# Two hybrid layers of attention, recurrence, state-space mixing and MLPs

A Trainium2 kernel in raw Bass, and a series of changes to it. Each change is traced through the code, then its result is given.

The sync engine streams weight chunks into four slots of `raw`; ScalarE writes a high part `whi`, VectorE the remainder `wlo`, both `LEAD = 4` chunks ahead, and TensorE multiplies them into two alternating `acc` buffers. Layer 1 runs attention, a gated recurrence and a convolution (`sc_conv_w`) as side work one tile behind the projections; layer 2 does the same with indexed attention and a state-space round, and each layer ends in an MLP of four groups. GpSimd loads gates and bias, and in layer 2 stages operands for TensorE in `xs_st`, `v_st`, `xt_st` and `col_st`. Every engine has its own program, and order between engines comes only from counted semaphores; loop indices are `At` objects, a constant base plus register terms, and `least()` returns the base alone.

## The inputs

The reference program's inputs, by name, type and shape:

~~~text
x: float32 [1, 256, 2048]
norm_mix_g: float32 [1, 2048]
w_in: float32 [1, 2048, 14336]
gate_b: float32 [1, 6144]
rel_table: float32 [32, 8]
w_attn_o: float32 [1, 1024, 2048]
lru_conv_w: float32 [1, 4, 1024]
lru_conv_b: float32 [1, 1024]
lru_wa: float32 [1, 8, 128, 128]
lru_ba: float32 [1, 1024]
lru_wx: float32 [1, 8, 128, 128]
lru_bx: float32 [1, 1024]
lru_lambda: float32 [1, 1024]
w_lru_o: float32 [1, 1024, 2048]
sc_conv_w: float32 [1, 3, 1024]
w_sc_o: float32 [1, 1024, 2048]
w_out: float32 [1, 2048, 2048]
norm_mlp_g: float32 [1, 2048]
w_mlp_up: float32 [1, 2048, 8192]
w_mlp_down: float32 [1, 8192, 2048]
final_g: float32 [2048]
g_mix_2: float32 [1, 2048]
w_in_2: float32 [1, 2048, 5728]
conv_w_2: float32 [1, 4, 1536]
conv_b_2: float32 [1, 1536]
dt_bias_2: float32 [1, 16]
a_log_2: float32 [1, 16]
d_skip_2: float32 [1, 16]
g_ssd_2: float32 [1, 1024]
g_q_2: float32 [1, 128]
g_k_2: float32 [1, 128]
g_kidx_2: float32 [1, 64]
w_out_2: float32 [1, 2048, 2048]
g_mlp_2: float32 [1, 2048]
w_up_2: float32 [1, 2048, 8192]
w_down_2: float32 [1, 8192, 2048]
~~~

## The kernel

This version passes the check below. Parts that the changes do not touch are left out, as marked.

~~~python
from contextlib import ExitStack
from types import SimpleNamespace
import numpy as np
import concourse.bass as bass
from concourse import mybir
F32 = mybir.dt.float32
F32R = mybir.dt.float32r
ALU = mybir.AluOpType
ACT = mybir.ActivationFunctionType
AX_X = mybir.AxisListType.X
ds = bass.ds
P = 128
T = 256
D = 2048
DT = D // P
KC = 8
CW = KC * P
NSLOT = 4
LEAD = 4
HEADS = 8
FF_GROUPS = 4
EPS = 1e-6
NEG = -1e30
TAKEN = -3e38
QK_SCALE = float(P) ** -0.5
# ... lines 26 to 28 left out
Y_CHUNKS = 16 * 9
OUT_CHUNKS = 32
MLP_CHUNKS = FF_GROUPS * 64
L2_UNITS = 1 + 4 + 4 + 8 + 12 + 16
B_Y = L1_CHUNKS
# ... lines 34 to 38 left out
CHUNKS = B_MLP2 + MLP_CHUNKS
A_Y = 64
# ... lines 41 to 45 left out
PARAMS = {}
# ... lines 47 to 55 left out
N_PARAMS = _at
DT_ROW = 96
WI_COL = 64
class At:
    def __init__(self, base, *terms):
        self.base, self.terms = base, terms
    def plus(self, k):
        return At(self.base + k, *self.terms)
    def times(self, k):
        return At(self.base * k, *[(i, s * k) for i, s in self.terms])
    def value(self, k=0):
        v = self.base + k
        for i, s in self.terms:
            v = i * s + v
        return v
    def mod(self, n):
        assert all(s % n == 0 for _, s in self.terms)
        return self.base % n
    def div(self, n):
        assert all(s % n == 0 for _, s in self.terms)
        return At(self.base // n, *[(i, s // n) for i, s in self.terms])
    def least(self):
        return self.base
class Steps:
    def __init__(self, eng, sem, per, rnd):
        self.eng, self.sem, self.per, self.rnd, self.k = eng, sem, per, rnd, 0
    def step(self, ins):
        ins.then_inc(self.sem, 1)
        self.k += 1
        assert self.k <= self.per
    def wait(self, k=None, eng=None):
        (eng or self.eng).wait_ge(self.sem, self.rnd.times(self.per).value(self.k if k is None else k))
def program(nc, x, stream, gates, params, consts, onehot, table, bias_scratch, out):
    with ExitStack() as ctx:
# ... lines 90 to 99 left out
        def psum(name):
            return ctx.enter_context(nc.psum_tensor(name, [P, 512], F32))[:, :]
# ... lines 102 to 135 left out
        L = sb("L", 384)[0]
# ... lines 137 to 144 left out
        U = take("bias", HEADS * T).rearrange("p (h t) -> p h t", t=T)
# ... lines 146 to 177 left out
        pS, pT, pV, pO, pG, pN = (psum(n) for n in ("pS", "pT", "pV", "pO", "pG", "pN"))
        names = """staged xs_staged x_landed x_landed2 par_landed cst_landed oh_landed tab_landed pads
            hi_done lo_done mm_done evacuated
            a_hi_ready a_ready sq_ready sq_added sq_zeroed stat_ready var_ready std_ready r_steps r_final x2_dve
            setup_act setup_dve sp_dve sp_act bias_ps bias_copied causal_landed bias_in
            scores_ready logits_ready nmax_ready probs_exp den_inv probs_ready probs_transposed pt_copied
            v_transposed v_copied pv_done attn_hi attn_ready
            lru_dve lru_act lru_pe sc_dve sc_act ev_aux gate_th mix_dve mix_hi mix_ready
            up_dve hid_hi hid_ready fin_act
            sm_pe sm_act sm_dve sm_dma cleared nh_sq nh_ready vt_pe vt_act idx_pe idx_relu idx_dve topk
            conv_dve conv_act xt_pe xt_act cb_pe cb_act ssd_bc ssd_em ssd_w ssd_m ssd_y ssd_dve ssd_z ssd_sq
            gn_dve gn_hi gn_ready out_landed""".split()
        s = SimpleNamespace(**{n: ctx.enter_context(nc.semaphore(n)) for n in names})
        landed = [ctx.enter_context(nc.semaphore(f"landed{k}")) for k in range(NSLOT)]
        wg_landed = [ctx.enter_context(nc.semaphore(f"wg_landed{k}")) for k in range(2)]
        bias_out = [ctx.enter_context(nc.semaphore(f"bias_out{k}")) for k in range(2)]
        def pcol(name, k=0):
            o = PARAMS[name]
            return par[:, ds(k.value(o), 1)] if isinstance(k, At) else par[:, o + k:o + k + 1]
        def apart(eng):
            eng.nop(nofuse=True)
        def tile(buf, m):
            return buf[:, ds(m.value(), 1), :].rearrange("p a t -> p (a t)")
        def lagged(eng, body):
            body(At(0), False)
            body(At(1), True)
            with eng.Fori(0, 3) as i:
                body(At(2, (i, 2)), True)
                body(At(3, (i, 2)), True)
        R = slice(DT_ROW, DT_ROW + 16)
        block = ctx.enter_context(nc.Block())
        @block.sync
        def _(sp):
            def load(c, slot):
                sp.dma_start(raw[:, slot, :], stream[ds(c, 1)].rearrange("a p c -> (a p) c")).then_inc(landed[slot], 16)
            sp.dma_start(par, params).then_inc(s.par_landed, 16)
            sp.dma_start(xT[:, 0:8, :], x[:, 0:8, :]).then_inc(s.x_landed, 16)
            load(0, 0)
            sp.dma_start(xT[:, 8:16, :], x[:, 8:16, :]).then_inc(s.x_landed2, 16)
            for c in range(1, NSLOT):
                load(c, c)
            sp.dma_start(cst, consts[:, 0:384]).then_inc(s.cst_landed, 16)
            sp.dma_start(oh[0:33, :], onehot).then_inc(s.oh_landed, 16)
            sp.dma_start(tab[0:33, :], table).then_inc(s.tab_landed, 16)
            whole = CHUNKS // NSLOT
            with sp.Fori(1, whole) as i:
                for k in range(NSLOT):
                    sp.wait_ge(s.lo_done, i * NSLOT + (k - NSLOT + 1))
                    load(i * NSLOT + k, k)
            for c in range(whole * NSLOT, CHUNKS):
                sp.wait_ge(s.lo_done, c - NSLOT + 1)
                load(c, c % NSLOT)
        @block.gpsimd
        def _(pool):
            for k in range(2):
                nc.gpsimd.memset(l1[k].xr, 0.0)
                nc.gpsimd.memset(l1[k].cx, 0.0)
            nc.gpsimd.memset(sqacc.rearrange("p k t -> p (k t)"), 0.0).then_inc(s.pads, 1)
            for h in range(HEADS):
                pool.wait_ge(s.bias_copied, h + 1)
                pool.dma_start(bias_scratch[h, 0:P * 512].rearrange("(p c) -> p c", p=P),
                               brow[:, h % 2, :]).then_inc(bias_out[h % 2], 16)
            for k in range(2):
                pool.wait_ge(bias_out[k], 16 * HEADS // 2)
            for h in range(HEADS):
                pool.dma_start(U[:, h, :], bias_scratch[h, 128:128 + P * 511].rearrange("(p c) -> p c", c=511)[:, 0:T])\
                    .then_inc(s.bias_in, 16)
            for k in range(2):
                pool.dma_start(wg[:, k, :], gates[:, T * k:T * k + T]).then_inc(wg_landed[k], 16)
            with pool.Fori(1, 4) as i:
                for k in range(2):
                    pool.wait_ge(s.lru_pe, i * 2 + (k - 1))
                    pool.dma_start(wg[:, k, :], gates[:, ds(i * (2 * T) + T * k, T)]).then_inc(wg_landed[k], 16)
            pool.wait_ge(s.evacuated, A_MLP1)
            pool.dma_start(causal, consts[:, 384:768]).then_inc(s.causal_landed, 16)
            nc.gpsimd.memset(kibd, 0.0)
            nc.gpsimd.memset(dtA.rearrange("p k t -> p (k t)"), 0.0)
            nc.gpsimd.memset(score, 0.0)
            nc.gpsimd.memset(cbuf, 0.0).then_inc(s.cleared, 1)
            COPY = nc.gpsimd.tensor_copy
            def stage_xs(i):
                pool.wait_ge(s.conv_dve, i.times(5).value(25))
                if i.least() > 0:
                    pool.wait_ge(s.xs_staged, i.value())
                    pool.wait_ge(s.xt_pe, i.value())
                apart(pool)
                COPY(xs_st, tile(xs, i)).then_inc(s.xs_staged, 1)
            stage_xs(At(0))
            with pool.Fori(0, 7) as i:
                stage_xs(At(1, (i, 1)))
            def stage_round(t):
                g, h = t.mod(2), t.div(2)
                if t.least() > 0:
                    pool.wait_ge(s.staged, t.value())
                    pool.wait_ge(s.pv_done, t.value(8))
                    pool.wait_ge(s.ssd_y, t.value())
                apart(pool)
                COPY(v_st, tile(vtk, h))
                COPY(xt_st.rearrange("p (s c) -> p s c", s=2), xtok[:, :, ds(h.times(128).value(512 * g), 128)])
                COPY(col_st, ident[:, ds(h.times(2).value(8 * g + DT_ROW), 2)]).then_inc(s.staged, 1)
            pool.wait_ge(s.vt_act, 4)
            pool.wait_ge(s.xt_act, 8)
            stage_round(At(0))
            stage_round(At(1))
            with pool.Fori(0, 3) as i:
                stage_round(At(2, (i, 2)))
                stage_round(At(3, (i, 2)))
        @block.scalar
        def _(act):
            A = nc.scalar.activation
            def prep(c):
                c = c.plus(LEAD)
                if c.least() >= CHUNKS:
                    return
                slot = c.mod(NSLOT)
                act.wait_ge(landed[slot], c.div(NSLOT).times(16).value(16))
                if c.least() >= NSLOT:
                    act.wait_ge(s.mm_done, c.value(1 - NSLOT))
                A(whi[:, slot, :], raw[:, slot, :], ACT.Copy).then_inc(s.hi_done, 1)
# ... lines 297 to 299 left out
            def norm_in(stage, m, gain, a):
                n = m.plus(16 * stage)
                if a is not None:
                    act.wait_ge(s.evacuated, a.value(1))
                    apart(act)
                A(tile(a_hi, m), tile(xT, m), ACT.Copy, scale=pcol(gain, m)).then_inc(s.a_hi_ready, 1)
                square_buffer(n)
                apart(act)
                A(sq[:, n.mod(2), :], tile(xT, m), ACT.Square).then_inc(s.sq_ready, 1)
            def std(n, rows=P):
                act.wait_ge(s.var_ready, n.value(1))
                A(rn[0:rows, 1, :], rn[0:rows, 0, :], ACT.Sqrt).then_inc(s.std_ready, 1)
# ... lines 312 to 325 left out
            def attn_hi(n, dst):
                act.wait_ge(s.pv_done, n.value(1))
                apart(act)
                A(dst, pO[:, 0:T], ACT.Copy).then_inc(s.attn_hi, 1)
            def side1(j, t):
# ... lines 331 to 335 left out
                if j == 2:
                    act.wait_ge(s.lru_pe, t.value(1))
                    apart(act)
                    lru.step(A(wk[:, 1, :], pG[:, 0:T], ACT.Tanh, bias=ba2[:, ds(t.value(), 1)], scale=0.5))
                    lru.step(A(wk[:, 2, :], pG[:, T:2 * T], ACT.Tanh, bias=bx2[:, ds(t.value(), 1)], scale=0.5))
# ... lines 341 to 349 left out
                if j == 5:
                    lru.k = 5
                    lru_d.wait(7)
                    lru.step(A(wk[:, 5, :], wk[:, 6, :], ACT.Sqrt))
                if j == 6:
                    lru.k = 6
                    lru_d.wait(10)
                    lru_d.wait(11)
                    lru.step(A(wk[:, 5, :], wk[:, 1, :], ACT.Tanh))
                if j == 7:
                    lru.k = 7
                    Steps(act, s.sc_dve, 5, t).wait(4)
                    apart(act)
                    A(tile(br[:, 2, 0], t), wk[:, 8, :], ACT.Copy).then_inc(s.sc_act, 1)
                    lru_d.wait(14)
                    apart(act)
                    lru.step(A(tile(br[:, 1, 0], t), wk[:, 7, :], ACT.Copy))
            act.wait_ge(s.par_landed, 16)
            act.wait_ge(s.x_landed, 16)
            for m in range(DT):
                if m == 8:
                    act.wait_ge(s.x_landed2, 16)
                norm_in(0, At(m), "g_mix1", None)
                if m in (5, 7, 9, 11):
                    prep(At((m - 5) // 2 - LEAD))
            A(ba2, par[:, PARAMS["lru_ba"]:PARAMS["lru_ba"] + 8], ACT.Copy, scale=0.5)
            A(bx2, par[:, PARAMS["lru_bx"]:PARAMS["lru_bx"] + 8], ACT.Copy, scale=0.5)
            A(gb2, par[:, PARAMS["gate_b"]:PARAMS["gate_b"] + 48], ACT.Copy, scale=0.5)
            A(convh, par[:, PARAMS["conv_w"]:PARAMS["conv_w"] + 60], ACT.Copy, scale=0.5)
            A(a_exp, pcol("a_log"), ACT.Exp).then_inc(s.setup_act, 1)
            act.wait_ge(s.setup_act, 1)
            act.wait_ge(s.sp_dve, 2)
            A(rn[:, 1, 0:8], rn[:, 0, 0:8], ACT.Exp).then_inc(s.sp_act, 1)
            for h in range(HEADS):
# ... lines 384 to 387 left out
            def tile1(i, side):
                for j in range(8):
                    c = i.times(16).plus(2 * j)
                    prep(c)
                    if i.base == 0 and j == 0:
                        std(At(0))
                    if side:
                        side1(j, i.plus(-1))
                    prep(c.plus(1))
            lagged(act, tile1)
            def mix(q, side):
                for h in range(2):
                    c = q.times(36).plus(B_Y + 18 * h)
                    for j in range(6):
                        prep(c.plus(2 * j))
                        if side and h == 0:
                            side1(j, At(7))
                        prep(c.plus(2 * j + 1))
                        act.wait_ge(s.evacuated, q.times(24).plus(A_Y + 12 * h + j).value(1))
                        apart(act)
                        b = q.times(4).plus(2 * h + j // 3 + 16 * (j % 3))
                        A(gth[:, j, :], gth[:, j, :], ACT.Tanh, bias=gb2[:, ds(b.value(), 1)], scale=0.5).then_inc(s.gate_th, 1)
                    if side and h == 0:
                        side1(6, At(7))
                        side1(7, At(7))
                    for k in range(2):
                        m = q.times(4).plus(2 * h + k)
                        for n in range(3):
                            prep(c.plus(12 + 3 * k + n))
                        act.wait_ge(s.mix_dve, m.times(2).value(2))
                        apart(act)
                        A(tile(b_hi, m), t2, ACT.Copy, scale=0.5).then_inc(s.mix_hi, 1)
            mix(At(0), True)
            with act.Fori(1, 4) as q:
                mix(At(0, (q, 1)), False)
            def out_tiles(b, a, stage, gain):
                with act.Fori(0, 8) as i:
                    for k in range(2):
                        c = At(b + 2 * k, (i, 4))
                        prep(c)
                        prep(c.plus(1))
                        norm_in(stage, At(k, (i, 2)), gain, At(a + k, (i, 2)))
            out_tiles(B_OUT1, A_OUT1, 1, "g_mlp1")
            def mlp(b, a, layer, norm):
                for g in range(FF_GROUPS):
                    def up(m):
                        n = m.plus(64 * layer + 16 * g)
                        c = m.times(2).plus(b + 64 * g)
                        prep(c)
                        if g == 0 and m.base == 0 and not m.terms:
                            std(At(norm))
                        prep(c.plus(1))
                        act.wait_ge(s.up_dve, n.times(2).value(2))
                        apart(act)
                        A(tile(b_hi, m), t2, ACT.Copy).then_inc(s.hid_hi, 1)
                    def down(m):
                        c = m.times(2).plus(b + 64 * g + 32)
                        prep(c)
                        prep(c.plus(1))
                        if g == FF_GROUPS - 1:
                            e = m.plus(a + 32 * g + 16)
                            if layer == 0:
                                fin1(m, e)
                            else:
                                act.wait_ge(s.evacuated, e.value(1))
                                act.dma_start(out[:, ds(m.value(), 1), :].rearrange("p a t -> p (a t)"), tile(xT, m)).then_inc(s.out_landed, 16)
                    up(At(0))
                    up(At(1))
                    with act.Fori(1, 8) as j:
                        up(At(0, (j, 2)))
                        up(At(1, (j, 2)))
                    with act.Fori(0, 7) as j:
                        down(At(0, (j, 2)))
                        down(At(1, (j, 2)))
                    down(At(14))
                    down(At(15))
            def fin1(m, e):
                act.wait_ge(s.evacuated, e.value(1))
                act.wait_ge(s.sq_added, m.value(32))
                apart(act)
                A(sq[:, 0, :], tile(xT, m), ACT.Square)
                A(tile(xT, m), tile(xT, m), ACT.Copy, scale=pcol("final_g", m)).then_inc(s.fin_act, 1)
                act.wait_ge(s.fin_act, m.value(1))
                apart(act)
                A(tile(a_hi, m), tile(xT, m), ACT.Copy, scale=pcol("g_mix2", m)).then_inc(s.a_hi_ready, 1)
                A(sq[:, 1, :], tile(xT, m), ACT.Square).then_inc(s.sq_ready, 1)
# ... lines 474 to 484 left out
            for k in range(4):
# ... lines 486 to 488 left out
                if k == 0:
                    act.wait_ge(s.sp_dve, 16 + 2)
                    A(rn[R, 1, :], rn[R, 0, :], ACT.Exp).then_inc(s.sp_act, 1)
                    act.wait_ge(s.sm_pe, 1)
# ... lines 493 to 500 left out
                std(At(4 + k), 64 if k == 0 else P)
                if k == 1:
                    act.wait_ge(s.nh_ready, 1)
                    act.wait_ge(s.cleared, 1)
                    act.dma_start(kibd[64:128, T:2 * T], kibd[0:64, 0:T]).then_inc(s.sm_dma, 16)
                head_sq(At(1 + k), qraw[:, (1 + k) % 2, :], At(A_L2 + 1 + k))
            def v_copy(n):
                act.wait_ge(s.vt_pe, n.value(1))
                A(tile(vtk, n), pV[:, 0:T], ACT.Copy).then_inc(s.vt_act, 1)
            for k in range(4):
                c = At(B_L2 + 10 + 2 * k)
                prep(c)
                prep(c.plus(1))
                if k == 0:
                    std(At(8))
                v_copy(At(k))
            def idx_relu(n):
                act.wait_ge(s.idx_pe, n.value(1))
                if n.least() > 0:
                    act.wait_ge(s.idx_dve, n.times(4).value())
                A(wk[:, 0, :], pT[:, 0:T], ACT.Relu)
                A(wk[:, 1:3, :].rearrange("p k t -> p (k t)"), pS[:, 0:2 * T], ACT.Relu).then_inc(s.idx_relu, 1)
            def tile_qi(i, side):
                c = i.times(2).plus(B_L2 + 18)
                prep(c)
                if side:
                    idx_relu(i.plus(-1))
                prep(c.plus(1))
# ... lines 529 to 532 left out
            for n in range(4):
# ... lines 534 to 538 left out
                conv_tanh(At(n))
            def xs_copy(n):
                act.wait_ge(s.xt_pe, n.value(1))
                apart(act)
                A(xtok[:, :, ds(n.times(128).value(), 128)], pV[:, 0:T].rearrange("p (s c) -> p s c", s=2), ACT.Copy)\
                    .then_inc(s.xt_act, 1)
            def tile_xs(i, side):
                c = i.times(2).plus(B_L2 + 42)
                prep(c)
                if side:
                    xs_copy(i.plus(-1))
                else:
                    act.wait_ge(s.cb_pe, 1)
# ... lines 552 to 556 left out
            W = wk[:, 2:5, :].rearrange("p k t -> p (k t)")
            def ssd_exp(t):
                act.wait_ge(s.ssd_em, t.value(1))
                apart(act)
                for h in range(2):
                    n = t.div(2).times(2).plus(8 * t.mod(2) + h)
# ... lines 563 to 568 left out
            def side2(j, t):
                n = t.plus(8)
                if j == 0:
                    attn_exp(n)
                if j == 1:
                    ssd_exp(t)
                if j == 2:
                    attn_pt(n)
                if j == 3:
                    attn_hi(n, tile(b_hi, n))
                    act.wait_ge(s.ssd_dve, t.times(4).value(3))
                    apart(act)
                    A(sq[:, 1, :], tile(yz, t.div(2).plus(4 * t.mod(2))), ACT.Square).then_inc(s.ssd_sq, 1)
            def tile_qz(i, side):
                c = i.times(4).plus(B_L2 + 58)
                for j in range(4):
                    prep(c.plus(j))
                    if not side and j == 0:
                        xs_copy(At(7))
                    if side and j < 3:
                        side2(j, i.plus(-1))
                    if j == 1:
                        head_sq(i.plus(5), qraw[:, i.mod(2), :], i.times(2).plus(A_L2 + 29))
                    if j == 3:
                        std(i.plus(9))
                        if side:
                            side2(3, i.plus(-1))
            lagged(act, tile_qz)
            for j in range(4):
                side2(j, At(7))
            for g in range(2):
# ... lines 600 to 607 left out
        def _(dve):
            V = nc.vector
            STT, TT, TS = V.scalar_tensor_tensor, V.tensor_tensor, V.tensor_scalar
            MUL, ADD, SUB, MAX, MIN = ALU.mult, ALU.add, ALU.subtract, ALU.max, ALU.min
            def prep(c):
                c = c.plus(LEAD)
                if c.least() >= CHUNKS:
                    return
                slot = c.mod(NSLOT)
                dve.wait_ge(s.hi_done, c.value(1))
                TT(wlo[:, slot, :], raw[:, slot, :], whi[:, slot, :].bitcast(F32), SUB).then_inc(s.lo_done, 1)
# ... lines 619 to 632 left out
            def rsqrt(n, scale, dst, rows=P, src=None):
                st = Steps(dve, s.r_steps, 5, n)
                v, y, w = rn[0:rows, 0, :], rn[0:rows, 2, :], rn[0:rows, 1, :]
                if src is None:
                    dve.wait_ge(s.stat_ready, n.value(1))
                    src = pN[0:rows, 0:T]
                TS(v, src, scale, EPS, MUL, ADD).then_inc(s.var_ready, 1)
                dve.wait_ge(s.std_ready, n.value(1))
                st.step(V.reciprocal(y, w))
                st.wait()
                st.step(TT(w, v, y, MUL))
                st.wait()
                st.step(TT(w, w, y, MUL))
                st.wait()
                st.step(TS(w, w, -0.5, 1.5, MUL, ADD))
                st.wait()
                st.step(TT(dst, w, y, MUL))
                st.wait()
# ... lines 651 to 680 left out
            def attn_logits(n, b0, b1):
# ... lines 682 to 687 left out
                V.tensor_reduce(nmx[:, 0:1], L[:, 0:128], AX_X, MAX, negate=True)
                V.tensor_reduce(nmx[:, 1:2], L[:, 128:384], AX_X, MAX, negate=True).then_inc(s.nmax_ready, 1)
            def attn_norm(n):
                dve.wait_ge(s.probs_exp, n.value(1))
# ... lines 692 to 757 left out
            for m in range(DT):
                norm_lo(0, At(m), "g_mix1")
                if m in (5, 7, 9, 11):
                    prep(At((m - 5) // 2 - LEAD))
            TS(nlam, par[:, PARAMS["lam"]:PARAMS["lam"] + 8], -1.0, None, MUL).then_inc(s.sp_dve, 1)
            softplus(m4sp, nlam, 0, lambda k: rn[:, k, 0:8])
            TS(m4sp, m4sp, -4.0, None, MUL).then_inc(s.setup_dve, 1)
# ... lines 765 to 787 left out
            def mix(q, side):
                for h in range(2):
                    c = q.times(36).plus(B_Y + 18 * h)
                    a = q.times(24).plus(A_Y + 12 * h)
                    for j in range(6):
                        prep(c.plus(2 * j))
                        if side and h == 0:
                            side1(j, At(7), 1)
                        evac(c.plus(2 * j + 1), a.plus(j), gth[:, j, :])
                        prep(c.plus(2 * j + 1))
                    if side and h == 0:
                        side1(6, At(7), 1)
                        side1(7, At(7), 1)
                    for k in range(2):
                        m = q.times(4).plus(2 * h + k)
                        st = Steps(dve, s.mix_dve, 2, m)
                        dve.wait_ge(s.gate_th, q.times(12).plus(6 * h + 3 * k + 3).value())
                        for n, g in enumerate((0, 2, 1)):
                            cn, an = c.plus(12 + 3 * k + n), a.plus(6 + 3 * k + n)
                            prep(cn)
                            acc_wait(cn)
                            dst = (t1, t2, t1)[n]
                            STT(dst, gth[:, 3 * k + g, :], 1.0, acc[an.mod(2)][:, 0:T], ADD, MUL).then_inc(s.evacuated, 1)
                            if n:
                                dve.wait_ge(s.evacuated, an.value(1))
                                st.step(TT(t2, t1, t2, ADD))
                                st.wait()
                        dve.wait_ge(s.mix_hi, m.value(1))
                        STT(tile(b_lo, m), t2, 0.5, tile(b_hi, m).bitcast(F32), MUL, SUB).then_inc(s.mix_ready, 1)
                        dve.wait_ge(s.mix_ready, m.value(1))
# ... lines 818 to 834 left out
            def mlp(b, a, layer, norm):
                for g in range(FF_GROUPS):
                    def up(m):
# ... lines 838 to 840 left out
                        prep(c)
                        if g == 0 and m.base == 0 and not m.terms:
                            rsqrt(At(norm), 1.0 / D, rB)
                            clear_sums(2 if layer == 0 else 5)
# ... lines 845 to 851 left out
                    def down(m):
                        c, e = m.times(2).plus(b + 64 * g + 32), m.plus(a + 32 * g + 16)
                        prep(c)
                        acc_wait(c.plus(1))
                        TT(tile(xT, m), tile(xT, m), acc[e.mod(2)][:, 0:T], ADD).then_inc(s.evacuated, 1)
                        prep(c.plus(1))
                        if g == FF_GROUPS - 1 and layer == 0:
                            norm_lo(2, m, "g_mix2", 2)
                    up(At(0))
                    up(At(1))
                    with dve.Fori(1, 8) as j:
                        up(At(0, (j, 2)))
                        up(At(1, (j, 2)))
                    with dve.Fori(0, 7) as j:
                        down(At(0, (j, 2)))
                        down(At(1, (j, 2)))
# ... lines 868 to 877 left out
            dve.wait_ge(s.x2_dve, 2)
            rsqrt(At(3), 1.0 / D, t1, src=t2)
            TT(rB, t1, r1B, MUL).then_inc(s.x2_dve, 1)
            dve.wait_ge(s.x2_dve, 3)
            clear_sums(3)
            evac(c.plus(1), At(A_L2), sm_t)
            prep(c.plus(1))
            dve.wait_ge(s.evacuated, A_L2 + 1)
            TS(sm_t[R], sm_t[R], pcol("dt_bias")[R], None, ADD).then_inc(s.sp_dve, 1)
            def head_norm(n, src, gain, dst, rows=P):
                rsqrt(n.plus(4), 1.0 / rows, t1[0:rows], rows)
                STT(dst, src, pcol(gain)[0:rows], t1[0:rows], MUL, MUL).then_inc(s.nh_ready, 1)
                dve.wait_ge(s.nh_ready, n.value(1))
            for k in range(4):
                c, a = At(B_L2 + 2 + 2 * k), At(A_L2 + 1 + k)
                prep(c)
                if k == 0:
                    dve.wait_ge(s.cleared, 1)
                    softplus(dtA[R, 0, :], sm_t[R], 1, lambda k: rn[R, k, :])
                    st = Steps(dve, s.sm_dve, 4, At(0))
                    st.step(TS(rn[R, 0, :], dtA[R, 0, :], a_exp[R], -1.0, MUL, MUL))
                    st.wait()
                    for h in range(2):
                        st.step(V.tensor_tensor_scan(dtA[R, 1, 128 * h:128 * h + 128], ones[R, :],
                                                     rn[R, 0, 128 * h:128 * h + 128], 0.0, MUL, ADD))
# ... lines 903 to 977 left out
            def side2(j, t):
                n, g = t.plus(8), t.mod(2)
                m = t.div(2).plus(4 * g)
                st = Steps(dve, s.ssd_dve, 4, t)
                if j == 0:
                    attn_logits(n, score[:, 0:128], score[:, 128:384])
                    dve.wait_ge(s.ssd_bc, t.value(1))
                    TT(wk[:, 0:2, :].rearrange("p k (c l) -> p (k c) l", c=2), pG.rearrange("p (k l) -> p k l", k=4),
                       tril.unsqueeze(1).to_broadcast([P, 4, 128]), ADD).then_inc(s.ssd_em, 1)
                if j == 1:
                    attn_norm(n)
                if j == 2:
                    dve.wait_ge(s.ssd_w, t.value(1))
                    for h in range(2):
                        w = W[:, 384 * h:384 * h + 384]
                        col = t.div(2).times(2).plus(8 * g + h)
                        STT(w[:, 0:256], w[:, 0:256], dt_tok[:, 0, ds(col.value(), 1)], cbt[:, g, 0:256], MUL, MUL)
                        last = STT(w[:, 256:384], w[:, 256:384], dt_tok[:, 1, ds(col.value(), 1)], cbt[:, g, 256:384], MUL, MUL)
                    last.then_inc(s.ssd_m, 1)
                if j == 3:
                    dve.wait_ge(s.ssd_y, t.value(1))
                    st.step(STT(wk[:, 6, :], tile(xs, m), pcol("d_skip", m), pV[:, 0:T], MUL, ADD))
                    dve.wait_ge(s.ssd_z, t.value(1))
                    st.step(STT(wk[:, 5, :], wk[:, 5, :], 1.0, zraw[:, g, :], ADD, MUL))
                    st.wait()
                    st.step(STT(tile(yz, m), wk[:, 6, :], 0.5, wk[:, 5, :], MUL, MUL))
                    attn_lo(n, tile(b_lo, n), tile(b_hi, n))
                    dve.wait_ge(s.ssd_sq, t.value(1))
                    if t.least() > 0:
                        dve.wait_ge(s.ssd_dve, t.times(4).value())
                    st.step(TT(sqacc[:, g, :], sqacc[:, g, :], sq[:, 1, :], ADD))
            W = wk[:, 2:5, :].rearrange("p k t -> p (k t)")
# ... lines 1010 to 1038 left out
        def _(pe):
            MM = nc.tensor.matmul
            def chunk(c, a, hi, lo, k0, start=True, stop=True, cols=P):
                slot, ps = c.mod(NSLOT), acc[a.mod(2)]
                pe.wait_ge(s.lo_done, c.value(1))
# ... lines 1044 to 1051 left out
            def stat(n, src, rows=P, dst=None):
                if n.least() > 0:
                    pe.wait_ge(s.var_ready, n.value())
                MM(pN[:, 0:T] if dst is None else dst, ones[0:rows, :], src, start=True, stop=True).then_inc(s.stat_ready, 1)
            def transposes(dst, srcs):
                for k, src in enumerate(srcs):
                    last = nc.tensor.transpose(dst[:, P * k:P * k + P], src, ident)
                return last
            def attn_scores(n, q, k):
                if n.least() > 0:
                    pe.wait_ge(s.logits_ready, n.value())
                MM(pS[:, 0:128], q[:, 0:128], k[:, 0:128], start=True, stop=True)
                MM(pS[:, 128:384], q[:, 128:256], k, start=True, stop=True).then_inc(s.scores_ready, 1)
            def attn_transpose(n):
                pe.wait_ge(s.probs_ready, n.value(1))
# ... lines 1067 to 1069 left out
            def attn_pv(n, v):
# ... lines 1071 to 1073 left out
                MM(pO[:, 0:T], v[:, 0:128], PTs[:, 0:T], start=True, stop=False)
                MM(pO[:, 128:T], v[:, 128:256], PTs[:, T:384], start=False, stop=True).then_inc(s.pv_done, 1)
            def side1(j, t, p):
                b = l1[p]
                if j == 0:
                    pe.wait_ge(s.evacuated, t.times(8).value(8))
                    attn_scores(t, b.q, b.k)
                    if t.least() > 0:
                        pe.wait_ge(s.v_copied, t.value())
                    transposes(pV, [b.v[:, 0:128], b.v[:, 128:256]]).then_inc(s.v_transposed, 1)
                if j == 1:
                    pe.wait_ge(s.lru_dve, t.times(15).value(4))
                    pe.wait_ge(wg_landed[p], t.div(2).times(16).value(16))
                    w = wg[:, p, :]
                    MM(pG[:, 0:T], w[:, 0:128], wk[:, 0, :], start=True, stop=True)
                    MM(pG[:, T:2 * T], w[:, 128:256], wk[:, 0, :], start=True, stop=True).then_inc(s.lru_pe, 1)
                if j == 2:
                    attn_transpose(t)
                if j == 3:
                    pe.wait_ge(s.v_copied, t.value(1))
                    attn_pv(t, vtok)
# ... lines 1095 to 1097 left out
            for h in range(HEADS):
                if h >= 2:
                    pe.wait_ge(s.bias_copied, h - 1)
                MM((pG if h % 2 else pO)[:, 0:512], tab[0:33, h:h + 1].to_broadcast([33, P]), oh[0:33, :],
                   start=True, stop=True).then_inc(s.bias_ps, 1)
            def tile1(i, side):
                for j in range(8):
# ... lines 1105 to 1119 left out
            def mix(q, side):
                for h in range(2):
                    c = q.times(36).plus(B_Y + 18 * h)
                    a = q.times(24).plus(A_Y + 12 * h)
                    for j in range(6):
                        chunk(c.plus(2 * j), a.plus(j), a_hi, a_lo, 0, stop=False)
                        chunk(c.plus(2 * j + 1), a.plus(j), a_hi, a_lo, 8, start=False)
                        if side and h == 0:
                            side1(j, At(7), 1)
                    for k in range(2):
                        for n, g in enumerate((0, 2, 1)):
                            if side and h == 0 and k == 0:
                                pe.wait_ge((s.attn_ready, s.sc_dve, s.lru_dve)[n], (8, 40, 120)[n])
                            chunk(c.plus(12 + 3 * k + n), a.plus(6 + 3 * k + n), br[:, g, 0], br[:, g, 1], 0)
            mix(At(0), True)
            with pe.Fori(1, 4) as q:
                mix(At(0, (q, 1)), False)
            def unit(c, a, hi, lo, ready=None, n=0):
                if ready is not None:
                    pe.wait_ge(ready, n + 8)
                chunk(c, a, hi, lo, 0, stop=False)
                if ready is not None:
                    pe.wait_ge(ready, n + 16)
                chunk(c.plus(1), a, hi, lo, 8, start=False)
            pe.wait_ge(s.mix_ready, 8)
            with pe.Fori(0, 8) as i:
                for k in range(2):
                    unit(At(B_OUT1 + 2 * k, (i, 4)), At(A_OUT1 + k, (i, 2)), b_hi, b_lo, s.mix_ready, 0)
            def mlp(b, a, layer, norm, stage):
                for g in range(FF_GROUPS):
                    def up(m):
                        unit(m.times(2).plus(b + 64 * g), m.plus(a + 32 * g), a_hi, a_lo,
                             s.a_ready if g == 0 else None, 16 * stage)
                        if g == 0 and m.base == 0 and not m.terms:
                            pe.wait_ge(s.sq_added, 16 * stage + 16)
                            stat(At(norm), sqacc[:, 0, :])
                    def down(m):
                        unit(m.times(2).plus(b + 64 * g + 32), m.plus(a + 32 * g + 16), b_hi, b_lo,
                             s.hid_ready, 64 * layer + 16 * g)
                    up(At(0))
                    up(At(1))
                    with pe.Fori(1, 8) as j:
                        up(At(0, (j, 2)))
                        up(At(1, (j, 2)))
                    with pe.Fori(0, 7) as j:
                        down(At(0, (j, 2)))
                        down(At(1, (j, 2)))
                    down(At(14))
                    down(At(15))
            mlp(B_MLP1, A_MLP1, 0, 1, 1)
            unit(At(B_L2), At(A_L2), a_hi, a_lo, s.a_ready, 32)
            pe.wait_ge(s.sq_added, 48)
            stat(At(2), sqacc[:, 0, :])
            MM(pN[:, T:2 * T], ones, sqacc[:, 1, :], start=True, stop=True).then_inc(s.stat_ready, 1)
            def head_stat(n, rows=P):
                pe.wait_ge(s.nh_sq, n.value(1))
                stat(n.plus(4), sq[0:rows, 0, :], rows)
            for k in range(4):
                unit(At(B_L2 + 2 + 2 * k), At(A_L2 + 1 + k), a_hi, a_lo)
                if k == 0:
                    pe.wait_ge(s.sp_dve, 17)
                    transposes(pV, [sm_t[:, 0:128], sm_t[:, 128:256]]).then_inc(s.sm_pe, 1)
                head_stat(At(k), 64 if k == 0 else P)
                if k == 2:
                    pe.wait_ge(s.sm_dve, 3)
                    transposes(pT, [dtA[:, h // 2, 128 * (h % 2):128 * (h % 2) + 128] for h in range(4)])
                    MM(pS[:, 0:16], dtA[:, 1, 127:128].to_broadcast([P, P]), ident[:, R], start=True, stop=True)\
                        .then_inc(s.sm_pe, 1)
            for k in range(4):
                unit(At(B_L2 + 10 + 2 * k), At(A_L2 + 5 + k), a_hi, a_lo)
                if k == 0:
                    head_stat(At(4))
                    pe.wait_ge(s.sm_act, 1)
# ... lines 1193 to 1196 left out
            def idx(n):
# ... lines 1198 to 1201 left out
                MM(pT[:, 0:T].rearrange("p (h k) -> p h k", h=2), q[:, 0:128],
                   kibd.rearrange("p (h k) -> p h k", h=2)[:, :, 0:128], start=True, stop=True)
                MM(pS[:, 0:2 * T], q[:, 128:256], kibd, start=True, stop=True).then_inc(s.idx_pe, 1)
            def tile_qi(i, side):
                unit(i.times(2).plus(B_L2 + 18), i.plus(A_L2 + 9), a_hi, a_lo)
# ... lines 1207 to 1217 left out
            def xs_transpose(n):
                pe.wait_ge(s.xs_staged, n.value(1))
                if n.least() > 0:
                    pe.wait_ge(s.xt_act, n.value())
                transposes(pV, [xs_st[:, 0:128], xs_st[:, 128:256]]).then_inc(s.xt_pe, 1)
            def tile_xs(i, side):
# ... lines 1224 to 1226 left out
                else:
                    pe.wait_ge(s.conv_dve, 20)
                    pe.wait_ge(s.vt_act, 4)
                    for g, ps in ((0, pG), (1, pO)):
                        MM(ps[:, 0:T], bc[:, g, 0:128], bc[:, 2 + g, :], start=True, stop=True)
                        last = MM(ps[:, T:384], bc[:, g, 128:256], bc[:, 2 + g, 128:256], start=True, stop=True)
                    last.then_inc(s.cb_pe, 1)
            lagged(pe, tile_xs)
            def side2(j, t):
                n, g = t.plus(8), t.mod(2)
                if j == 0:
                    pe.wait_ge(s.staged, t.value(1))
                    pe.wait_ge(s.nh_ready, t.value(6))
                    attn_scores(n, qN[:, t.mod(2), :], tile(kN, t.div(2)))
                    if t.least() > 0:
                        pe.wait_ge(s.ssd_w, t.value())
                    for h in range(2):
                        last = MM(pG[:, T * h:T * h + T], col_st[:, h:h + 1].to_broadcast([P, P]), dtA[:, 1, :],
                                  start=True, stop=True)
                    last.then_inc(s.ssd_bc, 1)
                if j == 2:
                    attn_transpose(n)
                if j == 3:
                    pe.wait_ge(s.ssd_m, t.value(1))
                    if t.least() > 0:
                        pe.wait_ge(s.ssd_dve, t.times(4).value(-3))
                    W = wk[:, 2:5, :].rearrange("p k t -> p (k t)")
                    for h in range(2):
                        y = pV[64 * h:64 * h + 64]
                        MM(y[:, 0:T], xt_st[:, 64 * h:64 * h + 64], W[:, 384 * h:384 * h + 256], start=True, stop=False)
                        last = MM(y[:, 128:T], xt_st[:, 128 + 64 * h:128 + 64 * h + 64], W[:, 384 * h + 256:384 * h + 384], start=False, stop=True)
                    last.then_inc(s.ssd_y, 1)
                    attn_pv(n, v_st)
# ... lines 1260 to 1288 left out
def columns(v):
    return v.reshape(-1, P).T
# ... lines 1291 to 1301 left out
def kernel(**inputs):
# ... lines 1303 to 1356 left out
    aps = [nc.dram_tensor(n, v.shape, F32, kind="ExternalInput").ap() for n, v in arrays.items()]
    by = dict(zip(arrays, aps))
    scratch = nc.dram_tensor("bias_scratch", (HEADS, P * 512), F32, kind="Internal").ap()
    out = nc.dram_tensor("out", (P, DT, T), F32, kind="ExternalOutput").ap()
# ... lines 1361 to 1365 left out
~~~

## The check

Each version is built for the chip and then run in the instruction-level simulator with its race detector on. The run must end, and the outputs must be finite and agree with the reference within bounds. A version can fail by a data race (a PSUM bank conflict among them), a semaphore race, a deadlock, NaN or inf, wrong values, a read of memory that it has not written, or a refusal by the build. The simulator fills memory that was never written with NaN and refuses most reads of bytes that still belong to an earlier tile.

## Change 1, to the kernel above

~~~diff
--- before.py
+++ after.py
@@ -258,17 +258,15 @@
             def stage_xs(i):
                 pool.wait_ge(s.conv_dve, i.times(5).value(25))
                 if i.least() > 0:
-                    pool.wait_ge(s.xs_staged, i.value())
                     pool.wait_ge(s.xt_pe, i.value())
                 apart(pool)
                 COPY(xs_st, tile(xs, i)).then_inc(s.xs_staged, 1)
             stage_xs(At(0))
-            with pool.Fori(0, 7) as i:
-                stage_xs(At(1, (i, 1)))
+            with pool.Fori(1, 8) as i:
+                stage_xs(At(0, (i, 1)))
             def stage_round(t):
                 g, h = t.mod(2), t.div(2)
                 if t.least() > 0:
-                    pool.wait_ge(s.staged, t.value())
                     pool.wait_ge(s.pv_done, t.value(8))
                     pool.wait_ge(s.ssd_y, t.value())
                 apart(pool)
@@ -279,9 +277,9 @@
             pool.wait_ge(s.xt_act, 8)
             stage_round(At(0))
             stage_round(At(1))
-            with pool.Fori(0, 3) as i:
-                stage_round(At(2, (i, 2)))
-                stage_round(At(3, (i, 2)))
+            with pool.Fori(1, 4) as i:
+                stage_round(At(0, (i, 2)))
+                stage_round(At(1, (i, 2)))
         @block.scalar
         def _(act):
             A = nc.scalar.activation
@@ -510,9 +508,9 @@
             for k in range(4):
                 c = At(B_L2 + 10 + 2 * k)
                 prep(c)
-                prep(c.plus(1))
                 if k == 0:
                     std(At(8))
+                prep(c.plus(1))
                 v_copy(At(k))
             def idx_relu(n):
                 act.wait_ge(s.idx_pe, n.value(1))
@@ -583,8 +581,6 @@
                 c = i.times(4).plus(B_L2 + 58)
                 for j in range(4):
                     prep(c.plus(j))
-                    if not side and j == 0:
-                        xs_copy(At(7))
                     if side and j < 3:
                         side2(j, i.plus(-1))
                     if j == 1:
@@ -887,7 +883,6 @@
             def head_norm(n, src, gain, dst, rows=P):
                 rsqrt(n.plus(4), 1.0 / rows, t1[0:rows], rows)
                 STT(dst, src, pcol(gain)[0:rows], t1[0:rows], MUL, MUL).then_inc(s.nh_ready, 1)
-                dve.wait_ge(s.nh_ready, n.value(1))
             for k in range(4):
                 c, a = At(B_L2 + 2 + 2 * k), At(A_L2 + 1 + k)
                 prep(c)
@@ -1177,7 +1172,6 @@
             for k in range(4):
                 unit(At(B_L2 + 2 + 2 * k), At(A_L2 + 1 + k), a_hi, a_lo)
                 if k == 0:
-                    pe.wait_ge(s.sp_dve, 17)
                     transposes(pV, [sm_t[:, 0:128], sm_t[:, 128:256]]).then_inc(s.sm_pe, 1)
                 head_stat(At(k), 64 if k == 0 else P)
                 if k == 2:
~~~

The change drops the `xs_staged`, `staged`, `nh_ready` and `sp_dve` waits, rebases both staging loops on `At(0, ...)` and `At(1, ...)`, moves `std(At(8))` ahead of a `prep`, and removes `xs_copy(At(7))`. Two things are to be checked: whether `xt_act` reaches the 8 that the pool engine awaits, and whether each `stage_round` refills `v_st` and `xt_st` only after the previous round's matmuls have read them.

`pool.wait_ge(s.xt_act, 8)` stands before `stage_round(At(0))`. Each `xs_copy` adds one to `xt_act`; `tile_xs` calls `xs_copy(i.plus(-1))` only with `side`, so tiles 1 to 7 give copies 0 to 6, seven increments. The eighth was `xs_copy(At(7))`, so the count stops at 7.

`least()` returns `self.base`. `stage_round(At(0, (i, 2)))` has base 0, so rounds 2, 4 and 6 carry neither the `pv_done` nor the `ssd_y` wait. Both faults lie behind the xs tiles at chunk `B_L2 + 42`.

An earlier one is met at `B_L2 + 2`. VectorE fills `sm_t` in `evac(c.plus(1), At(A_L2), sm_t)`, and the `dt_bias` add after it brings `sp_dve` to 17. The deleted `pe.wait_ge(s.sp_dve, 17)` held TensorE's `transposes(pV, [sm_t[:, 0:128], sm_t[:, 128:256]])` behind that add. The unit before them fills the other `acc`, from chunks prepared `LEAD = 4` ahead, while VectorE still has the waited steps of `rsqrt(At(3), 1.0 / D, t1, src=t2)` before its `evac`. TensorE's read and VectorE's write of `sm_t` are unordered: a data race.

Verdict: it fails with a data race.

Result: the version failed with a data race.

~~~text
RaceCondition: Single-core race (core 0)
WRITE(sm_t_103) without proper synchronization with prior op READ(sm_t_103) which is PE instruction #13637, but this WRITE is only synchronized with PE instructions through #13588.
Prior Instruction I-13282 :  PE Matmult out=[dt.float32@pV_set:[[512, 128], [1, 128]]] in=[dt.float32@cst_59_set:[[384, 128], [1, 128]], dt.float32@sm_t_103_set:[[256, 128], [1, 128]]] start_tensor_calc=True stop_tensor_calc=True is_transpose=True tile_size=(128, 128) tile_position=(0, 0) 
Current Instruction I-5557 : DVE TensorTensor wait:S[mm_done]>=562 out=[dt.float32@sm_t_103_set:[[256, 128], [1, 256]]] in=[dt.float32@acc0_set:[[512, 128], [1, 256]], dt.float32@rB_62_set:[[256, 128], [1, 256]]] op=AluOpType.mult  update:S[evacuated]++1
~~~

## Change 2, to the kernel above

This one passes the check and is taken as given; some later changes start from it.

~~~diff
--- before.py
+++ after.py
@@ -258,13 +258,12 @@
             def stage_xs(i):
                 pool.wait_ge(s.conv_dve, i.times(5).value(25))
                 if i.least() > 0:
-                    pool.wait_ge(s.xs_staged, i.value())
                     pool.wait_ge(s.xt_pe, i.value())
                 apart(pool)
                 COPY(xs_st, tile(xs, i)).then_inc(s.xs_staged, 1)
             stage_xs(At(0))
-            with pool.Fori(0, 7) as i:
-                stage_xs(At(1, (i, 1)))
+            with pool.Fori(1, 8) as i:
+                stage_xs(At(0, (i, 1)))
             def stage_round(t):
                 g, h = t.mod(2), t.div(2)
                 if t.least() > 0:
~~~

## Change 3, on top of change 2

~~~diff
--- before.py
+++ after.py
@@ -195,7 +195,7 @@
             o = PARAMS[name]
             return par[:, ds(k.value(o), 1)] if isinstance(k, At) else par[:, o + k:o + k + 1]
         def apart(eng):
-            eng.nop(nofuse=True)
+            eng.wait_ge(s.par_landed, 16)
         def tile(buf, m):
             return buf[:, ds(m.value(), 1), :].rearrange("p a t -> p (a t)")
         def lagged(eng, body):
@@ -258,6 +258,7 @@
             def stage_xs(i):
                 pool.wait_ge(s.conv_dve, i.times(5).value(25))
                 if i.least() > 0:
+                    pool.wait_ge(s.xs_staged, i.value())
                     pool.wait_ge(s.xt_pe, i.value())
                 apart(pool)
                 COPY(xs_st, tile(xs, i)).then_inc(s.xs_staged, 1)
@@ -278,9 +279,9 @@
             pool.wait_ge(s.xt_act, 8)
             stage_round(At(0))
             stage_round(At(1))
-            with pool.Fori(0, 3) as i:
-                stage_round(At(2, (i, 2)))
-                stage_round(At(3, (i, 2)))
+            with pool.Fori(1, 4) as i:
+                stage_round(At(0, (i, 2)))
+                stage_round(At(1, (i, 2)))
         @block.scalar
         def _(act):
             A = nc.scalar.activation
@@ -509,9 +510,9 @@
             for k in range(4):
                 c = At(B_L2 + 10 + 2 * k)
                 prep(c)
-                prep(c.plus(1))
                 if k == 0:
                     std(At(8))
+                prep(c.plus(1))
                 v_copy(At(k))
             def idx_relu(n):
                 act.wait_ge(s.idx_pe, n.value(1))
@@ -582,8 +583,6 @@
                 c = i.times(4).plus(B_L2 + 58)
                 for j in range(4):
                     prep(c.plus(j))
-                    if not side and j == 0:
-                        xs_copy(At(7))
                     if side and j < 3:
                         side2(j, i.plus(-1))
                     if j == 1:
@@ -1176,7 +1175,6 @@
             for k in range(4):
                 unit(At(B_L2 + 2 + 2 * k), At(A_L2 + 1 + k), a_hi, a_lo)
                 if k == 0:
-                    pe.wait_ge(s.sp_dve, 17)
                     transposes(pV, [sm_t[:, 0:128], sm_t[:, 128:256]]).then_inc(s.sm_pe, 1)
                 head_stat(At(k), 64 if k == 0 else P)
                 if k == 2:
~~~

The change makes `apart` a wait on `par_landed`, writes an `xs_staged` wait into `stage_xs`, rebases the `stage_round` loop, moves `std(At(8))`, and drops `xs_copy(At(7))` and PE's `sp_dve` wait. Two things are to be checked: whether looped rounds refill `v_st` and `xt_st` only after `pv_done` and `ssd_y` cover the previous round, and whether `xt_act` reaches the awaited 8.

`stage_round` puts its `staged`, `pv_done` and `ssd_y` waits under `if t.least() > 0:`, and `least()` returns `self.base`. The loop now passes `At(0, (i, 2))`, base 0, for rounds 2, 4 and 6, which therefore carry none of the three; `At(1, (i, 2))` keeps the waits for rounds 3, 5 and 7. Even rounds may refill `v_st` and `xt_st` before round t-1 has read them.

`xs_copy` runs for 0 to 6 in `tile_xs`, since the call needs `side`. Without `xs_copy(At(7))`, `xt_act` ends at 7 against the awaited 8, so the pool engine would stop before round 0.

Both lie behind the xs tiles at `B_L2 + 42`. At `B_L2 + 2`, TensorE transposes `sm_t` with its `pe.wait_ge(s.sp_dve, 17)` gone. VectorE writes `sm_t` by `evac(c.plus(1), At(A_L2), sm_t)` and only then performs the add that makes `sp_dve` 17. The preceding unit uses the other `acc` and chunks prepared `LEAD = 4` ahead, so TensorE can reach the transposes while VectorE is still in `rsqrt(At(3), 1.0 / D, t1, src=t2)`. That read and the `evac` write of `sm_t` race, and this is met first.

Verdict: it fails with a data race.

Result: the version failed with a data race.

~~~text
RaceCondition: Single-core race (core 0)
WRITE(sm_t_103) without proper synchronization with prior op READ(sm_t_103) which is PE instruction #13637, but this WRITE is only synchronized with PE instructions through #13588.
Prior Instruction I-13295 :  PE Matmult out=[dt.float32@pV_set:[[512, 128], [1, 128]]] in=[dt.float32@cst_59_set:[[384, 128], [1, 128]], dt.float32@sm_t_103_set:[[256, 128], [1, 128]]] start_tensor_calc=True stop_tensor_calc=True is_transpose=True tile_size=(128, 128) tile_position=(0, 0) 
Current Instruction I-5559 : DVE TensorTensor wait:S[mm_done]>=562 out=[dt.float32@sm_t_103_set:[[256, 128], [1, 256]]] in=[dt.float32@acc0_set:[[512, 128], [1, 256]], dt.float32@rB_62_set:[[256, 128], [1, 256]]] op=AluOpType.mult  update:S[evacuated]++1
~~~

## Change 4, to the kernel above

~~~diff
--- before.py
+++ after.py
@@ -279,9 +279,9 @@
             pool.wait_ge(s.xt_act, 8)
             stage_round(At(0))
             stage_round(At(1))
-            with pool.Fori(0, 3) as i:
-                stage_round(At(2, (i, 2)))
-                stage_round(At(3, (i, 2)))
+            with pool.Fori(1, 4) as i:
+                stage_round(At(0, (i, 2)))
+                stage_round(At(1, (i, 2)))
         @block.scalar
         def _(act):
             A = nc.scalar.activation
~~~

The change runs the `stage_round` loop from 1 to 4 with bases 0 and 1 in place of 0 to 3 with bases 2 and 3. Two things are to be checked: whether rounds 2 to 7 still get the right `g` and `h`, and whether each of them writes `v_st`, `xt_st` and `col_st` only after `pv_done` and `ssd_y` cover the previous round.

For i = 1, 2, 3, `At(0, (i, 2))` has the values 2, 4, 6; `mod(2)` gives 0 and `div(2)` gives `At(0, (i, 1))`, so h = 1, 2, 3. `At(1, (i, 2))` has 3, 5, 7 with g = 1 and h = i. These are the pairs that bases 2 and 3 gave, so every round copies the right tiles.

`least()` returns `self.base` and ignores the register term. Round 1 has base 1 and waits for `staged` 1, `pv_done` 9 and `ssd_y` 1. Round 2 has base 0: `if t.least() > 0:` is false when the program is built, and all three waits are absent. `apart(pool)` is a nop and awaits nothing.

Round 2's `COPY(v_st, tile(vtk, h))` therefore follows round 1's copies directly, and the last waits, `staged` 1, `pv_done` 9 and `ssd_y` 1, cover round 0 only. The Trainium skill's GPSIMD page says that consecutive Pool instructions are no barrier between the Q7 cores without a semaphore wait; the check also counts the two writes of `v_st`, though each core writes its own partitions in both, as a race, since no wait stands between them. Each core's FIFO would keep that pair in order on a chip, but TensorE's round 1 matmuls on `v_st` are equally unawaited and could read the wrong tile.

Verdict: it fails with a data race.

Result: the version failed with a data race.

~~~text
RaceCondition: Single-core race (core 0)
WRITE(gth_89) without proper synchronization with prior op WRITE(gth_89) which is Pool instruction #50, but this WRITE is only synchronized with Pool instructions through #49.
Prior Instruction I-273 :  PL TensorCopy out=[dt.float32@gth_89_set:[[1536, 128], [1, 256]]] in=[dt.float32@vtk_94_set:[[1024, 128], [1, 256]]] 
Current Instruction I-282 :  PL TensorCopy out=[dt.float32@gth_89_set:[[1536, 128], [1, 256]]] in=[dt.float32@vtk_94_set:R[Pool_tmp_287][[1024, 128], [1, 256]]] 
~~~

## Change 5, to the kernel above

~~~diff
--- before.py
+++ after.py
@@ -268,7 +268,6 @@
             def stage_round(t):
                 g, h = t.mod(2), t.div(2)
                 if t.least() > 0:
-                    pool.wait_ge(s.staged, t.value())
                     pool.wait_ge(s.pv_done, t.value(8))
                     pool.wait_ge(s.ssd_y, t.value())
                 apart(pool)
~~~

The change removes the pool engine's wait on its own semaphore `staged` at the head of `stage_round`. Two things are to be checked: whether the waits on `pv_done` and `ssd_y` imply that the previous round's copies into `v_st`, `xt_st` and `col_st` have finished, and whether all PE reads of those buffers, the `ssd_bc` matmuls on `col_st` included, end before they are rewritten.

`staged` is incremented once per round, on the third copy, into `col_st`. TensorE's `side2` for round t-1 begins at step 0 with `pe.wait_ge(s.staged, t.value(1))`, which is `staged` >= t for that round. Its step 3 issues the matmuls that raise `ssd_y` to t and `pv_done` to t + 8, eight having come from layer 1. The pool's waits for exactly those numbers therefore imply that round t-1's third copy completed. The skill's GPSIMD page says that a core starts its next instruction after finishing its share of the previous one, and that completion needs all eight cores; the copies into `v_st` and `xt_st` are then complete too.

TensorE reads `col_st` in the `ssd_bc` matmuls of step 0, `xt_st` in the `ssd_y` matmuls, and `v_st` in `attn_pv`, whose second matmul carries `pv_done`. Matmuls complete in program order by the skill's TensorE page, so `pv_done` >= t + 8 covers the `ssd_bc` reads as well, and `ssd_y` >= t covers both heads. Rounds 1 to 7 have bases 1, 2 or 3, so these two waits are emitted in each.

Verdict: it passes the check.

Result: the version passed the check.

## Change 6, on top of change 2

~~~diff
--- before.py
+++ after.py
@@ -195,7 +195,7 @@
             o = PARAMS[name]
             return par[:, ds(k.value(o), 1)] if isinstance(k, At) else par[:, o + k:o + k + 1]
         def apart(eng):
-            eng.nop(nofuse=True)
+            eng.wait_ge(s.par_landed, 16)
         def tile(buf, m):
             return buf[:, ds(m.value(), 1), :].rearrange("p a t -> p (a t)")
         def lagged(eng, body):
@@ -258,6 +258,7 @@
             def stage_xs(i):
                 pool.wait_ge(s.conv_dve, i.times(5).value(25))
                 if i.least() > 0:
+                    pool.wait_ge(s.xs_staged, i.value())
                     pool.wait_ge(s.xt_pe, i.value())
                 apart(pool)
                 COPY(xs_st, tile(xs, i)).then_inc(s.xs_staged, 1)
@@ -267,7 +268,6 @@
             def stage_round(t):
                 g, h = t.mod(2), t.div(2)
                 if t.least() > 0:
-                    pool.wait_ge(s.staged, t.value())
                     pool.wait_ge(s.pv_done, t.value(8))
                     pool.wait_ge(s.ssd_y, t.value())
                 apart(pool)
~~~

The change makes `apart` a wait on `par_landed` instead of a nop, writes an `xs_staged` wait into `stage_xs`, and removes the `staged` wait from `stage_round`. Two things are to be checked: whether a `par_landed` wait separates each preceding wait from its instruction as the nop did, and whether `pv_done` and `ssd_y` imply that the previous round's copies into `v_st`, `xt_st` and `col_st` have finished.

`par_landed` receives 16 from one transfer, `sp.dma_start(par, params).then_inc(s.par_landed, 16)`, and never falls. ScalarE awaits it before its first `norm_in`, and the pool reaches `apart` only after `conv_dve` 25. The new `apart` can therefore block nobody for good. The nop gave no order that could be lost; the new wait stands between the register-valued wait and the operation in program order, its own value 16 needs no register, and the earlier wait keeps its place in the stream.

In `stage_xs` the added `xs_staged` line sits under `if i.least() > 0:`. The calls pass `At(0)` and `At(0, (i, 1))`, base 0 each, so it emits nothing beyond the version it starts from.

In `stage_round` the bases of rounds 1 to 7 are 1, 2 and 3, so the `pv_done` and `ssd_y` waits are emitted. `pv_done` >= t + 8 needs step 3 of TensorE's round t-1, whose step 0 awaited `staged` >= t, raised by that round's last copy. Each Q7 core finishes its share of one copy before the next, so `v_st`, `xt_st` and `col_st` were written. TensorE's matmuls complete in order, so the reads have ended as well.

Verdict: it passes the check.

Result: the version passed the check.
